# One-sequence hybrid encoder: bidirectional gated linear attention, softmax attention, convolutional feed-forward layers

A Trainium2 kernel in Tile, and a series of changes to it. Each change is traced through the code, then its result is given.

The kernel keeps the residual as eight SBUF tiles `x[c]` and runs `gla`, `ffn`, `attention` and `ffn`, each adding its result to `x[c]` and, except the last, preparing the next `Norm`. Weights are loaded into `raw` tiles and split by `act` and `dve` into high and low F32R parts, so that `mm3` sums three products in PSUM. The eight PSUM banks are shared by four tags: `acc` 2, `s` 3, `pt` 2 and `po` 1. The attention loop counts t over 32 blocks (h, j) and `LAG2` steps more: each block runs `scores`, some steps of the generator `filler` that prepares the next two query heads, then `turn` and `mix` for blocks that lie `LAG` and `LAG2` back. Semaphores follow from the reads and writes of each tile, and a tile's first write waits until its tag has a slot whose earlier tile has been accessed for the last time.

## The inputs

The reference program's inputs, by name, type and shape:

~~~text
x: float32 [1, 512, 1024]
norm_mix: float32 [2, 1024]
norm_ffn: float32 [2, 1024]
gla_w_in: float32 [1, 1024, 3104]
gla_w_gate_up_f: float32 [1, 16, 512]
gla_b_gate_f: float32 [1, 512]
gla_w_gate_up_b: float32 [1, 16, 512]
gla_b_gate_b: float32 [1, 512]
gla_norm: float32 [1, 256]
gla_w_out: float32 [1, 1024, 1024]
attn_w_qkv: float32 [1, 1024, 1536]
attn_q_norm: float32 [1, 128]
attn_k_norm: float32 [1, 128]
attn_w_out: float32 [1, 1024, 1024]
ffn_w_up: float32 [2, 1024, 5632]
ffn_w_conv: float32 [2, 3, 5632]
ffn_b_conv: float32 [2, 5632]
ffn_w_down: float32 [2, 2816, 1024]
~~~

## The kernel

This version passes the check below.

~~~python
from contextlib import ExitStack
import concourse.bass as bass
from concourse import mybir
from concourse._compat import with_exitstack
from concourse.masks import make_identity, make_lower_triangular
F32 = mybir.dt.float32
F32R = mybir.dt.float32r
U8 = mybir.dt.uint8
AF = mybir.ActivationFunctionType
ALU = mybir.AluOpType
P = 128
S = 512
D = 1024
KC = D // P
NT = S // P
EPS = 1e-6
GH, DK, DV = 4, 128, 256
CHUNK = 64
QH, HD = 8, 128
DFF = 2816
FC = DFF // P
N_PARTS = 4
SEG_BANKS = (("acc", "acc", "pt", "pt"), ("s", "s", "s", "acc"), ("acc", "pt", "pt", "s"), ("s", "s", "acc", "acc"))
HS_LAG = 1
F_STEPS = 4
NORM_ON = 'dve'
QADD = 'dve'
SUB_ON = 'dve'
FFN_MUL = 'dve'
SS_ADD = 'dve'
YADD = 'pool'
LAGS = (4, 6)
GATES = ({1: 0, 2: 1, 4: 2, 5: 3, 7: 4}, {1: 5, 2: 6, 4: 7})
PC_NORM = 0
PC_BG = PC_NORM + 32
PC_QK = PC_BG + 8
PC_N = PC_QK + 4
@with_exitstack
def hybrid_encoder_kernel(
    ctx: ExitStack,
    tc,
    xT: bass.AP,
    par: bass.AP,
    conv: bass.AP,
    gla_norm: bass.AP,
    w_gate: bass.AP,
    rope: bass.AP,
    scan_mask: bass.AP,
    w_vg: bass.AP,
    w_r: bass.AP,
    w_kq: bass.AP,
    w_gout: bass.AP,
    w_akq: bass.AP,
    w_av: bass.AP,
    w_aout: bass.AP,
    w_up: bass.AP,
    w_down: bass.AP,
    out: bass.AP,
):
    nc = tc.nc
    pe, act, dve, pool, sync = nc.tensor, nc.scalar, nc.vector, nc.gpsimd, nc.sync
    mm = pe.matmul
    cp = ctx.enter_context(tc.tile_pool(name="cp", bufs=1))
    sp = ctx.enter_context(tc.tile_pool(name="sp", bufs=1))
    pp = ctx.enter_context(tc.tile_pool(name="pp", bufs=1, space=bass.MemoryType.PSUM))
    uid = [0]
    def nm(s):
        uid[0] += 1
        return f"{s}{uid[0]}"
    PS = {"acc": 2, "s": 3, "pt": 2, "po": 1}
    def bank(tag, n):
        return pp.tile([P, S], F32, tag=tag, bufs=PS[tag], name=nm(n))
    def pair(tag, bufs, dt, n):
        return sp.tile([P, 2 * S], dt, tag=tag, bufs=bufs, name=nm(n))
    def big(dt, n):
        return pair("g", 22, dt, n)
    def tmp(tag, n, w=S):
        return sp.tile([P, w], F32, tag=tag, bufs={"u": 4, "t": 6, "sq": 3}[tag], name=nm(n))
    def tiny(w, n, tag="tiny"):
        return sp.tile([P, 8], F32, tag=tag, bufs={"tiny": 36, "tiny2": 4}[tag], name=nm(n))[:, :w]
    x = [cp.tile([P, S], F32, name=f"x{c}") for c in range(KC)]
    prm = cp.tile([P, PC_N], F32, name="prm")
    class Weights:
        def __init__(self):
            self.todo, self.made, self.raw = [], {}, {}
        def add(self, src):
            for i in range(src.shape[0]):
                self.todo += [(src, i, 0), (src, i, 1)]
        def make(self, key):
            src, i, h = key
            if h == 0 and (id(src), i) not in self.raw:
                t = sp.tile([P, 4 * S], F32, tag="raw", bufs=2, name=nm("raw"))
                sync.dma_start(t, src[i])
                self.raw[id(src), i] = t
            r = self.raw[id(src), i][:, h * 2 * S : (h + 1) * 2 * S]
            hi, lo = pair("wh", 3, F32R, "wh"), pair("wl", 3, F32R, "wl")
            self.split(hi, lo, r, 2 if src is w_vg and i < 2 else 1)
            self.made[id(src), i, h] = (hi, lo)
        def split(self, hi, lo, r, pieces):
            n = 2 * S // pieces
            for q in range(pieces):
                sl = slice(q * n, (q + 1) * n)
                act.activation(hi[:, sl], r[:, sl], AF.Copy)
                dve.tensor_tensor(lo[:, sl], r[:, sl], hi[:, sl].bitcast(F32), ALU.subtract)
        def half(self, src, n):
            key = (id(src), n // 2, n % 2)
            while key not in self.made:
                self.make(self.todo.pop(0))
            if self.todo:
                self.make(self.todo.pop(0))
            return self.made.pop(key)
    W = Weights()
    up = [w_up[i] for i in range(2)]
    down = [w_down[i] for i in range(2)]
    for a in (w_vg, w_kq, w_gout, up[0], down[0]):
        W.add(a)
    qk_order = [w_akq[i : i + 1] for i in range(w_akq.shape[0])]
    for a in qk_order[:2] + [w_av] + qk_order[2:] + [w_aout, up[1], down[1]]:
        W.add(a)
    act.dma_start(prm, par)
    raw = [sp.tile([P, 4 * S], F32, tag="raw", bufs=2, name=f"first{i}") for i in range(2)]
    for c in range(KC):
        sync.dma_start(x[c], xT[c * P : (c + 1) * P, :])
        r = slice((c % 4) * S, (c % 4 + 1) * S)
        sync.dma_start(raw[c // 4][:, r], w_vg[c // 4, :, r])
        W.raw[id(w_vg), c // 4] = raw[c // 4]
    ident = cp.tile([P, P], F32, name="ident")
    make_identity(nc, ident)
    two = tmp("u", "two")
    dve.memset(two[:, :P], 2.0 ** -5)
    dve.memset(two[:, P : 2 * P], -(2.0 ** -6))
    warm = bank("po", "warm")
    for i in range(8):
        mm(warm[:, :P], two[:, :P], two[:, P : 2 * P], start=i == 0, stop=i == 7)
    halfneg = cp.tile([P, 8], F32, name="halfneg")
    dve.tensor_copy(halfneg, warm[:, :8])
    ones = cp.tile([P, 1], F32, name="ones")
    dve.memset(ones, 1.0 / D)
    bd = cp.tile([P, 2], F32, name="bd")
    dve.memset(bd, 0.0)
    dve.memset(bd[0:64, 0:1], 1.0 / HD)
    dve.memset(bd[64:128, 1:2], 1.0 / HD)
    def rsqrt_eps(src, w, n, scale=None, tag="tiny"):
        t = tiny(w, n, tag)
        if scale is None:
            dve.tensor_scalar(t, src, EPS, None, ALU.add)
        else:
            dve.tensor_scalar(t, src, scale, EPS, ALU.mult, ALU.add)
        r = tiny(w, n, tag)
        pool.tensor_tensor(r, t, halfneg[:, :w], ALU.pow)
        return r
    def bcast_rows(cols):
        ps = bank("po", "bc")
        for j in range(NT):
            mm(ps[:, j * P : (j + 1) * P], cols[j], ident, start=True, stop=True)
        return ps
    class Norm:
        def __init__(self, idx):
            self.idx = idx
            self.ss = None
            self.hl = [None] * KC
            self.done = 0
        def chunk(self, c, late=False):
            w = prm[:, PC_NORM + self.idx * KC + c : PC_NORM + self.idx * KC + c + 1]
            t = pair("xhl", 8, F32R, "xhl")
            act.activation(t[:, :S], x[c], AF.Copy, scale=w)
            dve.scalar_tensor_tensor(t[:, S:], x[c], w, t[:, :S].bitcast(F32), ALU.mult, ALU.subtract)
            self.hl[c] = (t[:, :S], t[:, S:])
            if not late:
                self.square(c)
        def square(self, c, late=False):
            q = tmp("sq", "sq")
            act.activation(q, x[c], AF.Square)
            if self.ss is None:
                self.ss = q
            else:
                (pool if SS_ADD == 'pool' or (SS_ADD == 'mid' and late) else dve).tensor_tensor(self.ss, self.ss, q, ALU.add)
            self.done += 1
        def tokens(self):
            assert self.done == KC
            ps = bank("po", "ms")
            for j in range(NT):
                mm(ps[:, j : j + 1], self.ss[:, j * P : (j + 1) * P], ones, start=True, stop=True)
            r = rsqrt_eps(ps[:, :NT], NT, "rtok")
            self.rtok = cp.tile([P, NT], F32, name=nm("rtok"))
            dve.tensor_copy(self.rtok, r)
        def rows(self):
            b = bcast_rows([self.rtok[:, j : j + 1].to_broadcast([P, P]) for j in range(NT)])
            self.R = sp.tile([P, S], F32, tag="R", bufs=1, name=nm("R"))
            dve.tensor_copy(self.R, b)
    def mm3(ps, wh, wl, mh, ml, start, stop):
        mm(ps, wh, mh, start=start, stop=False)
        mm(ps, wh, ml, start=False, stop=False)
        mm(ps, wl, mh, start=False, stop=stop)
    def feature_steps(wh, wl, hl, ps):
        for k in range(KC):
            sl = slice(k * P, (k + 1) * P)
            mm3(ps, wh[:, sl], wl[:, sl], *hl[k], k == 0, k == KC - 1)
            yield
    def feature_tile(*a):
        for _ in feature_steps(*a):
            pass
    def token_steps(src, i0, hl, ps, width, per_half):
        for hf in range(KC // per_half):
            wh, wl = W.half(src, i0 + hf)
            for kk in range(per_half):
                k = hf * per_half + kk
                sl = slice(kk * width, (kk + 1) * width)
                for j in range(NT):
                    js = slice(j * P, (j + 1) * P)
                    xh, xl = hl[k][0][:, js], hl[k][1][:, js]
                    st, sp_ = k == 0, k == KC - 1
                    mm(ps[j][:, :width], xh, wh[:, sl], start=st, stop=False)
                    mm(ps[j][:, :width], xh, wl[:, sl], start=False, stop=False)
                    mm(ps[j][:, :width], xl, wh[:, sl], start=False, stop=sp_)
                yield
    def token_tiles(*a):
        for _ in token_steps(*a):
            pass
    def out_steps(src, hl, nxt):
        pss, ws = {}, {}
        def part(ng, ks):
            if ng not in pss:
                pss[ng] = [bank("s" if ng % 2 else "acc", "op") for _ in range(2)]
            for k in ks:
                hf, kk = divmod(k, 4)
                if (ng, hf) not in ws:
                    ws[ng, hf] = W.half(src, ng * 2 + hf)
                wh, wl = ws[ng, hf]
                for n in range(2):
                    sl = slice((kk * 2 + n) * P, (kk * 2 + n + 1) * P)
                    mm3(pss[ng][n], wh[:, sl], wl[:, sl], *hl[k], k == 0, k == KC - 1)
                yield
        def end(ng):
            for n in range(2):
                c = ng * 2 + n
                dve.tensor_tensor(x[c], x[c], pss[ng][n], ALU.add)
                if nxt is not None:
                    nxt.chunk(c)
        yield from part(0, range(6))
        yield from part(1, range(6))
        for ng in range(2):
            yield from part(ng, (6, 7))
            end(ng)
        for ng in (2, 3):
            yield from part(ng, range(KC))
            end(ng)
    def gla(norm, nxt):
        for c in range(KC):
            norm.chunk(c, late=True)
        gc = big(F32, "gconst")
        mfull = gc[:, 0 : S + 1]
        gnw = gc[:, 640 : 640 + DV]
        v = [big(F32, "v") for _ in range(NT)]
        g = [big(F32, "g") for _ in range(NT)]
        def seg(i, between=None):
            ps = [bank(tag, "vg") for tag in SEG_BANKS[i]]
            for n, _ in enumerate(token_steps(w_vg, i * 4, norm.hl, ps, S, 2)):
                if between is not None:
                    between(n)
            return ps
        def seg_out(ps, dst, h):
            for j in range(NT):
                o = dst[j][:, h * S : (h + 1) * S]
                r = norm.rtok[:, j : j + 1]
                dve.tensor_scalar(o, ps[j], r, None, ALU.mult)
        ps = seg(0)
        for c in range(KC):
            norm.square(c, True)
        norm.tokens()
        seg_out(ps, v, 0)
        sync.dma_start(mfull, scan_mask)
        sync.dma_start(gnw, gla_norm)
        smask = cp.tile([P, P], U8, name="smask")
        tri = gc[:, 896 : 896 + P]
        make_lower_triangular(nc, tri, val=1.0, diag=False)
        dve.tensor_copy(smask, tri)
        cw = cp.tile([P, 2 * 2 * FC * 4], F32, name="cw")
        rraw = sp.tile([P, KC * 32], F32, tag="sq", bufs=3, name="rraw")
        sync.dma_start(rraw, w_r)
        rwh = pair("wh", 3, F32R, "rwh")
        rwl = pair("wl", 3, F32R, "rwl")
        rv = rraw.rearrange("p (k o c) -> p k o c", k=KC, o=1).to_broadcast([P, KC, 4, 32])
        act.activation(rwh.rearrange("p (k o c) -> p k o c", k=KC, o=4), rv, AF.Copy)
        dve.tensor_tensor(rwl.rearrange("p (k o c) -> p k o c", k=KC, o=4), rv,
                          rwh.bitcast(F32).rearrange("p (k o c) -> p k o c", k=KC, o=4), ALU.subtract)
        graw = pair("xg", 1, F32, "graw") if False else sp.tile([P, 4 * S], F32, tag="raw", bufs=2, name="graw")
        for i in range(4):
            sync.dma_start(graw[i * 32 : (i + 1) * 32, : 2 * S], w_gate)
        gst = big(F32R, "gst")
        act.activation(gst, graw[:, : 2 * S], AF.Copy)
        dve.tensor_tensor(gst[64:128, :], graw[64:128, : 2 * S], gst[64:128, :].bitcast(F32), ALU.subtract)
        rp = bank("s", "rp")
        feature_tile(rwh, rwl, norm.hl, rp)
        norm.rows()
        rf = tmp("u", "rf")
        dve.tensor_tensor(rf, rp, norm.R, ALU.mult)
        rst = sp.tile([P, S], F32R, tag="u", bufs=4, name="rst")
        act.activation(rst, rf, AF.Copy)
        for lo in (32, 96):
            dve.tensor_tensor(rst[lo : lo + 32, :], rf[lo : lo + 32, :], rst[lo : lo + 32, :].bitcast(F32), ALU.subtract)
        EK, FQ, FK, DD = {}, {}, {}, {}
        act.preload_act_table_set("natural_log_exp_and_others")
        def gate(n):
                h, d = divmod(n, 2)
                z = bank("po", "z")
                col = (d * GH + h) * P
                mm(z, gst[:, col : col + P], rst, start=True, stop=True)
                b = prm[:, PC_BG + d * GH + h : PC_BG + d * GH + h + 1]
                a = tmp("u", "ga")
                act.activation(a, z, AF.Abs, bias=b)
                m = tmp("u", "gm")
                dve.tensor_scalar(m, z, b, 0.0, ALU.add, ALU.min)
                act.activation(a, a, AF.Exp, scale=-1.0)
                act.activation(a, a, AF.Ln, bias=1.0)
                pool.tensor_tensor(m, m, a, ALU.subtract)
                if d == 0:
                    dve.tensor_tensor_scan(a, mfull[:, 0:S], m, 0.0, ALU.mult, ALU.add)
                else:
                    dve.tensor_tensor_scan(a[:, ::-1], mfull[:, 1 : S + 1][:, ::-1], m[:, ::-1], 0.0,
                                           ALU.mult, ALU.add)
                e = big(F32, "ek")
                act.activation(e[:, :S], a, AF.Exp, scale=1.0 / 16)
                act.activation(e[:, S:], a, AF.Exp, scale=-1.0 / 16)
                tot = e[:, (63 if d == 0 else 0) : S : 64].rearrange("p (s o) -> p s o", o=2)
                fi, se = (0, 1) if d == 0 else (1, 0)
                fq, fk, dd = tiny(8, "fq"), tiny(8, "fk"), tiny(4, "dd")
                fq3 = fq.rearrange("p (s o) -> p s o", o=2)
                fk3 = fk.rearrange("p (s o) -> p s o", o=2)
                pool.memset(fq3[:, :, fi], 1.0)
                dve.tensor_copy(fq3[:, :, se], tot[:, :, fi])
                dve.tensor_copy(fk3[:, :, se], tot[:, :, se])
                dve.tensor_tensor(dd, tot[:, :, 0], tot[:, :, 1], ALU.mult)
                dve.tensor_copy(fk3[:, :, fi], dd)
                EK[h, d], FQ[h, d], FK[h, d], DD[h, d] = e, fq, fk, dd
        def some(at):
            return lambda n: gate(at[n]) if n in at else None
        seg_out(seg(1, some(GATES[0])), v, 1)
        seg_out(seg(2, some(GATES[1])), g, 0)
        seg_out(seg(3), g, 1)
        oh = [None] * KC
        def proj(h):
            kqt = big(F32, "kq")
            psk = bank("acc", "k")
            feature_tile(*W.half(w_kq, 2 * h), norm.hl, psk)
            dve.tensor_tensor(kqt[:, S:], psk, norm.R, ALU.mult)
            psq = bank("acc", "q")
            feature_tile(*W.half(w_kq, 2 * h + 1), norm.hl, psq)
            dve.scalar_tensor_tensor(kqt[:, :S], psq, DK ** -0.5, norm.R, ALU.mult, ALU.mult)
            return kqt
        def core(h, kqt, then):
            ends = []
            for d in range(2):
                e = EK[h, d]
                dve.tensor_tensor(e[:, :S], e[:, :S], kqt[:, :S], ALU.mult)
                dve.tensor_tensor(e[:, S:], e[:, S:], kqt[:, S:], ALU.mult)
                f = big(F32, "end")
                v3 = lambda t: t.rearrange("p (c t) -> p c t", t=CHUNK)
                bc = lambda t: t.rearrange("p (c o) -> p c o", o=1).to_broadcast([P, 8, CHUNK])
                dve.tensor_tensor(v3(f[:, :S]), v3(e[:, :S]), bc(FQ[h, d]), ALU.mult)
                pool.tensor_tensor(v3(f[:, S:]), v3(e[:, S:]), bc(FK[h, d]), ALU.mult)
                ends.append(f)
            at = tmp("t", "at")
            banks = []
            for d in range(2):
                e, f = EK[h, d], ends[d]
                b = bank("s", "in")
                for s in range(NT):
                    o = s * P
                    mm(b[:, o : o + P], e[:, S + o : S + o + P], e[:, o : o + P], start=True, stop=True)
                    ks, qs = (o, o + CHUNK) if d == 0 else (o + CHUNK, o)
                    pr = ks - o
                    mm(b[pr : pr + CHUNK, qs : qs + CHUNK], e[:, S + ks : S + ks + CHUNK],
                       f[:, qs : qs + CHUNK], start=True, stop=True)
                banks.append(b)
            act.activation(at, banks[0], AF.Copy)
            at3 = at.rearrange("p (s c) -> p s c", c=P)
            msk = smask.rearrange("p (o c) -> p o c", o=1).to_broadcast([P, NT, P])
            dve.copy_predicated(at3, msk, banks[1].rearrange("p (s c) -> p s c", c=P))
            st = {}
            hs = slice(h * DV, (h + 1) * DV)
            for d in range(2):
                f = ends[d]
                order = [0, 1, 2] if d == 0 else [3, 2, 1]
                kt = bank("pt", "kt")
                for i, s in enumerate(order):
                    pe.transpose(kt[:, i * P : (i + 1) * P], f[:, S + s * P : S + (s + 1) * P], ident)
                kts = tmp("t", "kts")
                act.activation(kts[:, : 3 * P], kt[:, : 3 * P], AF.Copy)
                sa = tmp("t", "sa")
                sb = tmp("t", "sb") if d == 0 else st["b"]
                st["b"] = sb
                step = 1 if d == 0 else -1
                kv = bank("s", "kv")
                kv2 = bank("po", "kv2")
                place = [kv[:, :DV], kv[:, DV:], kv2[:, :DV]]
                slot = [sa[:, :DV], sa[:, DV:], sb[:, d * DV : (d + 1) * DV]]
                for i, s in enumerate(order):
                    mm(place[i], kts[:, i * P : (i + 1) * P], v[s][:, hs], start=True, stop=True)
                act.activation(slot[0], place[0], AF.Copy)
                for i in (1, 2):
                    dve.scalar_tensor_tensor(slot[i], slot[i - 1], DD[h, d][:, order[i] : order[i] + 1],
                                             place[i], ALU.mult, ALU.add)
                for i, s in enumerate(order):
                    st[d, s + step] = slot[i]
            if then is not None:
                then()
            oss = tiny(4, "oss")
            og = []
            for s in range(NT):
                if s % 2 == 0:
                    bo = bank("s", "o")
                po = bo[:, (s % 2) * DV : (s % 2 + 1) * DV]
                parts = [(at[:, s * P : (s + 1) * P], v[s][:, hs])]
                for d in range(2):
                    if (d, s) in st:
                        parts.append((ends[d][:, s * P : (s + 1) * P], st[d, s]))
                for i, (l, r) in enumerate(parts):
                    mm(po, l, r, start=i == 0, stop=i == len(parts) - 1)
                og.append(po)
            for s in range(NT):
                junk = tmp("sq", "junk", DV)
                act.activation(junk, og[s], AF.Square, accum_out=oss[:, s : s + 1])
            ors = rsqrt_eps(oss, NT, "ors", 1.0 / DV)
            for s in range(NT):
                dve.scalar_tensor_tensor(g[s][:, hs], og[s], ors[:, s : s + 1], g[s][:, hs], ALU.mult, ALU.mult)
        def tail(h):
            for c in (2 * h, 2 * h + 1):
                tp = bank("pt", "tp")
                for s in range(NT):
                    pe.transpose(tp[:, s * P : (s + 1) * P], g[s][:, c * P : (c + 1) * P], ident)
                t = pair("xhl", 8, F32R, "oT")
                act.activation(t[:, :S], tp, AF.Copy)
                dve.tensor_tensor(t[:, S:], tp, t[:, :S].bitcast(F32), ALU.subtract)
                oh[c] = (t[:, :S], t[:, S:])
        kqt = proj(0)
        for j in range(NT):
            act.activation(g[j], g[j], AF.Silu)
            pool.tensor_tensor(g[j].rearrange("p (h c) -> p h c", c=DV), g[j].rearrange("p (h c) -> p h c", c=DV),
                               gnw.rearrange("p (o c) -> p o c", o=1).to_broadcast([P, GH, DV]), ALU.mult)
        for h in range(GH):
            nxtk = proj(h + 1) if h + 1 < GH else None
            core(h, kqt, (lambda: tail(h - 1)) if h else None)
            kqt = nxtk
        sync.dma_start(cw, conv)
        osteps = out_steps(w_gout, oh, nxt)
        for _ in range(12):
            next(osteps)
        tail(GH - 1)
        for _ in osteps:
            pass
        return cw
    def ffn(layer, norm, cw, nxt):
        hl = []
        for m in range(FC):
            res, pss = [], []
            for t in range(2):
                ps = bank("s" if t else "acc", "up")
                feature_tile(*W.half(up[layer], 2 * m + t), norm.hl, ps)
                pss.append(ps)
                if m == 0 and t == 0:
                    norm.tokens()
                elif m == 0:
                    norm.rows()
            for t in range(2):
                ps = pss[t]
                cc = ((layer * 2 + t) * FC + m) * 4
                w = lambda i: cw[:, cc + i : cc + i + 1]
                u = tmp("u", "u")
                dve.tensor_tensor(u, ps, norm.R, ALU.mult)
                y = tmp("t", "y")
                act.activation(y, u, AF.Identity, scale=w(1), bias=w(3))
                dve.scalar_tensor_tensor(y[:, 1:], u[:, : S - 1], w(0), y[:, 1:], ALU.mult, ALU.add)
                dve.scalar_tensor_tensor(y[:, : S - 1], u[:, 1:], w(2), y[:, : S - 1], ALU.mult, ALU.add)
                res.append(y)
            act.activation(res[1], res[1], AF.Silu)
            (pool if FFN_MUL == 'pool' else dve).tensor_tensor(res[0], res[0], res[1], ALU.mult)
            t = big(F32R, "gu")
            act.activation(t[:, :S], res[0], AF.Copy)
            dve.tensor_tensor(t[:, S:], res[0], t[:, :S].bitcast(F32), ALU.subtract)
            hl.append((t[:, :S], t[:, S:]))
        cur = None
        for c in range(KC):
            ps = bank("acc", "dn")
            for k in range(FC):
                u = c * FC + k
                if u % 8 == 0:
                    cur = W.half(down[layer], u // 8)
                sl = slice((u % 8) * P, (u % 8 + 1) * P)
                mm3(ps, cur[0][:, sl], cur[1][:, sl], *hl[k], k == 0, k == FC - 1)
            dve.tensor_tensor(x[c], x[c], ps, ALU.add)
            if nxt is not None:
                nxt.chunk(c)
            else:
                sync.dma_start(out[c * P : (c + 1) * P, :], x[c])
    def attention(norm, nxt):
        act.preload_act_table_set("natural_log_exp_and_others")
        cs = big(F32, "rope")
        sync.dma_start(cs, rope)
        cos, sin = cs[:, :S], cs[:, S:]
        r2 = cp.tile([P, NT], F32, name="r2")
        def scale_tok(sq, extra, keep):
            ps = bank("pt", "hs")
            for j in range(NT):
                mm(ps[:, 2 * j : 2 * j + 2], sq[:, j * P : (j + 1) * P], bd, start=True, stop=True)
            t = tiny(8, "hs", "tiny2")
            t3 = t.rearrange("p (j e) -> p j e", e=2)
            bc = lambda a: a.rearrange("p (j o) -> p j o", o=1).to_broadcast([P, NT, 2])
            dve.tensor_tensor(t3, ps[:, :8].rearrange("p (j e) -> p j e", e=2), bc(r2), ALU.mult)
            r = rsqrt_eps(t, 8, "hr", tag="tiny2")
            o = cp.tile([P, 8], F32, name=nm(keep))
            dve.scalar_tensor_tensor(o.rearrange("p (j e) -> p j e", e=2), r.rearrange("p (j e) -> p j e", e=2),
                                     extra, bc(norm.rtok), ALU.mult, ALU.mult)
            return o
        def roped(i, wcol, extra, keep, tag="acc"):
            pa, pb = bank(tag, "A"), bank(tag, "B")
            yield from feature_steps(*W.half(qk_order[i], 0), norm.hl, pa)
            yield from feature_steps(*W.half(qk_order[i], 1), norm.hl, pb)
            qa, qb = tmp("sq", "qa"), tmp("sq", "qb")
            act.activation(qa, pa, AF.Square)
            act.activation(qb, pb, AF.Square)
            (pool if QADD == 'pool' else dve).tensor_tensor(qa, qa, qb, ALU.add)
            for _ in range(HS_LAG):
                yield
            sc = scale_tok(qa, extra, keep)
            wa, wb = prm[:, wcol : wcol + 1], prm[:, wcol + 1 : wcol + 2]
            t = [tmp("u", "rt") for _ in range(4)]
            for dst, src, w, tab in ((t[0], pa, wa, cos), (t[1], pb, wb, sin), (t[2], pa, wa, sin), (t[3], pb, wb, cos)):
                dve.scalar_tensor_tensor(dst, src, w, tab, ALU.mult, ALU.mult)
                if tag == "acc" and keep == "qsc":
                    yield
            res = []
            for e in range(2):
                r = slice(64 * e, 64 * e + 64)
                y = tmp("t", "ry")
                (pool if SUB_ON == 'pool' else dve).tensor_tensor(y[0:64, :], t[0][r, :], t[1][r, :], ALU.subtract)
                (pool if YADD == 'pool' else dve).tensor_tensor(y[64:128, :], t[2][r, :], t[3][r, :], ALU.add)
                res.append(y)
                if tag == "acc" and keep == "qsc":
                    yield
            return res, sc
        def split(y, tile_):
            act.activation(tile_[:, :S], y, AF.Copy)
            dve.tensor_tensor(tile_[:, S:], y, tile_[:, :S].bitcast(F32), ALU.subtract)
        def whole(gen):
            while True:
                try:
                    next(gen)
                except StopIteration as e:
                    return e.value
        def kpair():
            ky, ksc = yield from roped(0, PC_QK + 2, 1.0, "ksc")
            kk = []
            for e in range(2):
                if e == 0:
                    yield
                ps = bcast_rows([ksc[:, 2 * j + e : 2 * j + e + 1].to_broadcast([P, P]) for j in range(NT)])
                dve.tensor_tensor(ky[e], ky[e], ps, ALU.mult)
                t = big(F32R, "k")
                split(ky[e], t)
                kk.append(t)
            return kk
        heads = {}
        def qpair(i, tag="acc"):
            ys, sc = yield from roped(1 + i, PC_QK, HD ** -0.5, "qsc", tag)
            for e in range(2):
                t = big(F32R, "q")
                split(ys[e], t)
                if tag == "acc" and e == 0:
                    yield
                heads[2 * i + e] = (t, sc, e)
        def run(gen, n):
            for _ in range(n):
                next(gen)
        kg, qg = kpair(), qpair(0, "s")
        run(kg, 16)
        norm.tokens()
        dve.tensor_tensor(r2, norm.rtok, norm.rtok, ALU.mult)
        run(qg, 4)
        run(kg, 1)
        run(qg, 2)
        run(kg, 1)
        run(qg, 8)
        kk = whole(kg)
        run(qg, 2)
        ps = [bank("acc" if j < 2 else "pt", "av") for j in range(NT)]
        vg2 = token_steps(w_av, 0, norm.hl, ps, 2 * HD, 4)
        run(vg2, 4)
        whole(qg)
        whole(vg2)
        vh, vl = big(F32R, "vh"), big(F32R, "vl")
        for j in range(NT):
            sl = slice(j * 256, (j + 1) * 256)
            act.activation(vh[:, sl], ps[j][:, :256], AF.Copy, scale=norm.rtok[:, j : j + 1])
            dve.scalar_tensor_tensor(vl[:, sl], ps[j][:, :256], norm.rtok[:, j : j + 1], vh[:, sl].bitcast(F32),
                                     ALU.mult, ALU.subtract)
        oh = [None] * QH
        probs, pts, pos = {}, {}, {}
        def scores(h, j):
            qt, sc, e = heads[h]
            kt = kk[h // 4]
            js = slice(j * P, (j + 1) * P)
            s = bank("s", "s")
            mm3(s, qt[:, js], qt[:, S + j * P : S + (j + 1) * P], kt[:, :S], kt[:, S:], True, True)
            scj = sc[:, 2 * j + e : 2 * j + e + 1]
            mx, nb, sm, rc = (tiny(1, n) for n in ("mx", "nb", "sm", "rc"))
            dve.reduce_max(mx, s, axis=mybir.AxisListType.X)
            dve.tensor_scalar(nb, mx, scj, -1.0, ALU.mult, ALU.mult)
            p = tmp("t", "p")
            act.activation(p, s, AF.Exp, scale=scj, bias=nb, accum_out=sm)
            dve.reciprocal(rc, sm)
            if NORM_ON == "act" or NORM_ON == "mix" and j % 2:
                act.activation(p, p, AF.Copy, scale=rc)
            elif NORM_ON in ("dve", "mix"):
                dve.tensor_scalar(p, p, rc, None, ALU.mult)
            else:
                pool.tensor_scalar(p, p, rc, 1.0, ALU.mult, ALU.mult)
            probs[h, j] = p
        def turn(h, j):
            hf, i = divmod(j, 2)
            if i == 0:
                pts[h, hf] = tuple(big(F32R, n).rearrange("p (k q) -> p k q", q=256) for n in ("pth", "ptl"))
            ph3, pl3 = pts[h, hf]
            p = probs.pop((h, j))
            tp = bank("pt", "pt")
            for k in range(NT):
                pe.transpose(tp[:, k * P : (k + 1) * P], p[:, k * P : (k + 1) * P], ident)
            isl = slice(i * P, (i + 1) * P)
            tp3 = tp.rearrange("p (k q) -> p k q", q=P)
            act.activation(ph3[:, :, isl], tp3, AF.Copy)
            dve.tensor_tensor(pl3[:, :, isl], tp3, ph3[:, :, isl].bitcast(F32), ALU.subtract)
        def mix(h, hf):
            ph3, pl3 = pts.pop((h, hf))
            vo = (h // 4) * HD
            if hf == 0:
                pos[h] = bank("po", "po")
            dst = pos[h][:, hf * 256 : (hf + 1) * 256]
            for k in range(NT):
                vsl = slice(k * 256 + vo, k * 256 + vo + HD)
                mm3(dst, vh[:, vsl], vl[:, vsl], ph3[:, k, :], pl3[:, k, :], k == 0, k == NT - 1)
            if hf == 1:
                t = big(F32R, "oT") if h < 4 else pair("xhl", 8, F32R, "oT")
                split(pos[h], t)
                oh[h] = (t[:, :S], t[:, S:])
        LAG, LAG2 = LAGS
        early = 0
        blocks = [(h, j) for h in range(QH) for j in range(NT)]
        filler = qpair(1)
        osteps = out_steps(w_aout, oh, nxt)
        for t in range(len(blocks) + LAG2):
            if t < len(blocks):
                h, j = blocks[t]
                if j == 0 and h % 2 == 0 and h:
                    whole(filler)
                    filler = qpair(h // 2 + 1) if h < 6 else None
                scores(h, j)
                if filler is not None:
                    for _ in range(F_STEPS):
                        next(filler, None)
            if LAG <= t < len(blocks) + LAG:
                turn(*blocks[t - LAG])
            if t >= LAG2:
                h, j = blocks[t - LAG2]
                if j % 2 == 1:
                    mix(h, j // 2)
                    if h == 5 and j == 3:
                        early = 12
            if t >= len(blocks) - 1 and early:
                n = min(early, 3)
                run(osteps, n)
                early -= n
        run(osteps, early)
        whole(osteps)
    norms = [Norm(i) for i in range(4)]
    nxt = lambda i: norms[i] if i < N_PARTS else None
    cw = gla(norms[0], nxt(1))
    if N_PARTS > 1:
        ffn(0, norms[1], cw, nxt(2))
    if N_PARTS > 2:
        attention(norms[2], nxt(3))
    if N_PARTS > 3:
        ffn(1, norms[3], cw, None)
    else:
        for c in range(KC):
            sync.dma_start(out[c * P : (c + 1) * P, :], x[c])
def _layout(inputs):
    import numpy as np
    i = {k: np.asarray(v) for k, v in inputs.items()}
    con = np.ascontiguousarray
    a = {}
    a["xT"] = con(i["x"][0].T)
    fm = lambda w: w.reshape(-1, P).T
    q, k = i["attn_q_norm"][0], i["attn_k_norm"][0]
    dup = lambda w: np.concatenate([w, w])[:, None]
    a["par"] = con(np.concatenate(
        [fm(i["norm_mix"][0]), fm(i["norm_ffn"][0]), fm(i["norm_mix"][1]), fm(i["norm_ffn"][1]),
         fm(i["gla_b_gate_f"][0]), fm(i["gla_b_gate_b"][0]),
         dup(q[:64]), dup(q[64:]), dup(k[:64]), dup(k[64:])], axis=1))
    cv = np.concatenate([i["ffn_w_conv"], i["ffn_b_conv"][:, None, :]], axis=1)
    a["conv"] = con(cv.reshape(2, 4, 2 * FC, P).transpose(3, 0, 2, 1).reshape(P, -1))
    a["gla_norm"] = con(np.broadcast_to(i["gla_norm"][0], (P, DV)))
    wg = np.zeros((32, 1024), np.float32)
    wg[:16, :512] = i["gla_w_gate_up_f"][0]
    wg[16:, 512:] = i["gla_w_gate_up_b"][0]
    a["w_gate"] = wg
    inv = (10000.0 ** (-np.arange(32) / 32)).astype(np.float32)
    row = np.repeat(np.arange(8, dtype=np.float32), 64)
    col = np.tile(np.arange(64, dtype=np.float32), 8)
    ang = np.concatenate([row[:, None] * inv, col[:, None] * inv], axis=1).T.astype(np.float64)
    ang = np.concatenate([ang, ang])
    a["rope"] = con(np.concatenate([np.cos(ang), np.sin(ang)], axis=1).astype(np.float32))
    sm = np.ones((P, S + 1), np.float32)
    sm[:, ::CHUNK] = 0.0
    a["scan_mask"] = sm
    w = i["gla_w_in"][0]
    ks = lambda m: m.reshape(m.shape[0] // P, P, -1)
    vg = ks(w[:, 1024:3072]).reshape(2, 4, P, 4, S)
    a["w_vg"] = con(vg.transpose(3, 0, 2, 1, 4).reshape(8, P, 4 * S))
    a["w_r"] = con(ks(w[:, 3072:]).transpose(1, 0, 2).reshape(P, KC * 32))
    qk = ks(w[:, :1024]).reshape(KC, P, 2, GH, P)[:, :, ::-1]
    a["w_kq"] = con(qk.transpose(3, 1, 2, 0, 4).reshape(GH, P, 4 * S))
    def outw(m):
        return con(ks(m).reshape(KC, P, 4, 2, P).transpose(2, 1, 0, 3, 4).reshape(4, P, 4 * S))
    a["w_gout"] = outw(i["gla_w_out"][0])
    w = i["attn_w_qkv"][0]
    def halves(m):
        n = m.shape[1] // 256
        t = m.reshape(KC, P, n, 2, 2, 64)
        return t.transpose(2, 1, 4, 0, 3, 5).reshape(n, P, 4 * S)
    a["w_akq"] = con(np.concatenate([halves(w[:, 1024:1280]), halves(w[:, :1024])]))
    a["w_av"] = con(ks(w[:, 1280:]).transpose(1, 0, 2).reshape(1, P, 4 * S))
    a["w_aout"] = outw(i["attn_w_out"][0])
    up = i["ffn_w_up"].reshape(2, KC, P, 2, FC, P)
    a["w_up"] = con(up.transpose(0, 4, 2, 3, 1, 5).reshape(2, FC, P, 4 * S))
    dn = i["ffn_w_down"].reshape(2, FC, P, KC, P)
    dn = dn.transpose(0, 3, 1, 2, 4).reshape(2, KC * FC // 16, 16, P, P)
    a["w_down"] = con(dn.transpose(0, 1, 3, 2, 4).reshape(2, -1, P, 4 * S))
    return a
def kernel(**inputs):
    import numpy as _np
    import concourse.bacc as _bacc
    import concourse.tile as _tile
    from concourse import mybir as _mybir
    from concourse.bass_utils import run_bass_kernel_spmd as _run
    nc = _bacc.Bacc("TRN2", target_bir_lowering=False, num_devices=1)
    arrays, args = {}, {}
    for name, a in _layout(inputs).items():
        arrays[f"in_{name}_dram"] = a
        args[name] = nc.dram_tensor(f"in_{name}_dram", a.shape, _mybir.dt.from_np(a.dtype), kind="ExternalInput").ap()
    args["out"] = nc.dram_tensor("out_0_dram", (D, S), _mybir.dt.from_np(_np.dtype("float32")), kind="ExternalOutput").ap()
    with _tile.TileContext(nc) as tc:
        hybrid_encoder_kernel(tc, **args)
    r = _run(nc, [arrays], core_ids=[0])
    return _np.ascontiguousarray(r.results[0]["out_0_dram"].T)[None]
~~~

## The check

Each version is built for the chip and then run in the instruction-level simulator with its race detector on. The run must end, and the outputs must be finite and agree with the reference within bounds. A version can fail by a data race (a PSUM bank conflict among them), a semaphore race, a deadlock, NaN or inf, wrong values, a read of memory that it has not written, or a refusal by the build. The simulator fills memory that was never written with NaN and refuses most reads of bytes that still belong to an earlier tile. Tile gives a tile its slot at its first write; tiles of one tag take their slots in the order in which the code first writes them, while other ready work may be reordered; a deadlock over slots is found when the kernel is built.

## Change 1, to the kernel above

~~~diff
--- before.py
+++ after.py
@@ -609,12 +609,7 @@
             p = tmp("t", "p")
             act.activation(p, s, AF.Exp, scale=scj, bias=nb, accum_out=sm)
             dve.reciprocal(rc, sm)
-            if NORM_ON == "act" or NORM_ON == "mix" and j % 2:
-                act.activation(p, p, AF.Copy, scale=rc)
-            elif NORM_ON in ("dve", "mix"):
-                dve.tensor_scalar(p, p, rc, None, ALU.mult)
-            else:
-                pool.tensor_scalar(p, p, rc, 1.0, ALU.mult, ALU.mult)
+            pool.tensor_scalar(p, p, rc, 1.0, ALU.mult, ALU.mult)
             probs[h, j] = p
         def turn(h, j):
             hf, i = divmod(j, 2)
@@ -642,7 +637,7 @@
                 t = big(F32R, "oT") if h < 4 else pair("xhl", 8, F32R, "oT")
                 split(pos[h], t)
                 oh[h] = (t[:, :S], t[:, S:])
-        LAG, LAG2 = LAGS
+        LAG, LAG2 = 3, 5
         early = 0
         blocks = [(h, j) for h in range(QH) for j in range(NT)]
         filler = qpair(1)
@@ -655,7 +650,7 @@
                     filler = qpair(h // 2 + 1) if h < 6 else None
                 scores(h, j)
                 if filler is not None:
-                    for _ in range(F_STEPS):
+                    for _ in range(4):
                         next(filler, None)
             if LAG <= t < len(blocks) + LAG:
                 turn(*blocks[t - LAG])
~~~

The change always normalises the softmax tile `p` on `pool`, sets the lags of `turn` and `mix` to 3 and 5, and writes the filler step count as a literal 4. Two things are to be checked: whether the six `t` slots serve every live `p` and `ry` tile in first-write order without a cyclic wait, and whether the first twelve `osteps` read only `oh` entries already set by `mix`.

`scores` writes one `p` per block and `turn` reads it three blocks later, so four `p` tiles are live before each `turn`. A filler takes 25 `next` calls: 16 for the two `feature_steps`, one `HS_LAG` yield, four for the `rt` products, calls 22 and 23 for the `ry` tiles, 24 and 25 for their `split`. At four per block both `ry` tiles are written in the sixth block, after its `p`: 4 + 2 = 6 live. That block then splits one `ry` and turns one `p`, so the seventh starts with 3 + 1 and adds one. Each slot is freed by a reader coded before the write that needs it, so no wait closes on itself. `pool.tensor_scalar` rewrites `p` in place and takes no slot.

`mix(5, 1)` runs at t = 23 + 5 = 28 and is followed by `early = 12`. Three steps run at each of t = 31 to 34. They are `part(0, range(6))` and `part(1, range(6))`, which read `hl[0]` to `hl[5]`, all set by t = 28. `oh[6]` and `oh[7]` are read in `whole(osteps)`, after `mix(7, 1)` at t = 36.

Verdict: it passes the check.

Result: the version passed the check.

## Change 2, on top of change 1

~~~diff
--- before.py
+++ after.py
@@ -20,16 +20,9 @@
 DFF = 2816
 FC = DFF // P
 N_PARTS = 4
-SEG_BANKS = (("acc", "acc", "pt", "pt"), ("s", "s", "s", "acc"), ("acc", "pt", "pt", "s"), ("s", "s", "acc", "acc"))
 HS_LAG = 1
-F_STEPS = 4
-NORM_ON = 'dve'
-QADD = 'dve'
-SUB_ON = 'dve'
-FFN_MUL = 'dve'
-SS_ADD = 'dve'
-YADD = 'pool'
-LAGS = (4, 6)
+F_STEPS = 5
+LAGS = (3, 5)
 GATES = ({1: 0, 2: 1, 4: 2, 5: 3, 7: 4}, {1: 5, 2: 6, 4: 7})
 PC_NORM = 0
 PC_BG = PC_NORM + 32
@@ -168,13 +161,13 @@
             self.hl[c] = (t[:, :S], t[:, S:])
             if not late:
                 self.square(c)
-        def square(self, c, late=False):
+        def square(self, c):
             q = tmp("sq", "sq")
             act.activation(q, x[c], AF.Square)
             if self.ss is None:
                 self.ss = q
             else:
-                (pool if SS_ADD == 'pool' or (SS_ADD == 'mid' and late) else dve).tensor_tensor(self.ss, self.ss, q, ALU.add)
+                pool.tensor_tensor(self.ss, self.ss, q, ALU.add)
             self.done += 1
         def tokens(self):
             assert self.done == KC
@@ -254,7 +247,7 @@
         v = [big(F32, "v") for _ in range(NT)]
         g = [big(F32, "g") for _ in range(NT)]
         def seg(i, between=None):
-            ps = [bank(tag, "vg") for tag in SEG_BANKS[i]]
+            ps = [bank("acc" if j < 2 else "pt", "vg") for j in range(NT)]
             for n, _ in enumerate(token_steps(w_vg, i * 4, norm.hl, ps, S, 2)):
                 if between is not None:
                     between(n)
@@ -266,7 +259,7 @@
                 dve.tensor_scalar(o, ps[j], r, None, ALU.mult)
         ps = seg(0)
         for c in range(KC):
-            norm.square(c, True)
+            norm.square(c)
         norm.tokens()
         seg_out(ps, v, 0)
         sync.dma_start(mfull, scan_mask)
@@ -303,7 +296,7 @@
         act.preload_act_table_set("natural_log_exp_and_others")
         def gate(n):
                 h, d = divmod(n, 2)
-                z = bank("po", "z")
+                z = bank("s", "z")
                 col = (d * GH + h) * P
                 mm(z, gst[:, col : col + P], rst, start=True, stop=True)
                 b = prm[:, PC_BG + d * GH + h : PC_BG + d * GH + h + 1]
@@ -377,6 +370,8 @@
             at3 = at.rearrange("p (s c) -> p s c", c=P)
             msk = smask.rearrange("p (o c) -> p o c", o=1).to_broadcast([P, NT, P])
             dve.copy_predicated(at3, msk, banks[1].rearrange("p (s c) -> p s c", c=P))
+            if then is not None:
+                then()
             st = {}
             hs = slice(h * DV, (h + 1) * DV)
             for d in range(2):
@@ -403,8 +398,6 @@
                                              place[i], ALU.mult, ALU.add)
                 for i, s in enumerate(order):
                     st[d, s + step] = slot[i]
-            if then is not None:
-                then()
             oss = tiny(4, "oss")
             og = []
             for s in range(NT):
@@ -474,7 +467,7 @@
                 dve.scalar_tensor_tensor(y[:, : S - 1], u[:, 1:], w(2), y[:, : S - 1], ALU.mult, ALU.add)
                 res.append(y)
             act.activation(res[1], res[1], AF.Silu)
-            (pool if FFN_MUL == 'pool' else dve).tensor_tensor(res[0], res[0], res[1], ALU.mult)
+            pool.tensor_tensor(res[0], res[0], res[1], ALU.mult)
             t = big(F32R, "gu")
             act.activation(t[:, :S], res[0], AF.Copy)
             dve.tensor_tensor(t[:, S:], res[0], t[:, :S].bitcast(F32), ALU.subtract)
@@ -507,7 +500,7 @@
             t3 = t.rearrange("p (j e) -> p j e", e=2)
             bc = lambda a: a.rearrange("p (j o) -> p j o", o=1).to_broadcast([P, NT, 2])
             dve.tensor_tensor(t3, ps[:, :8].rearrange("p (j e) -> p j e", e=2), bc(r2), ALU.mult)
-            r = rsqrt_eps(t, 8, "hr", tag="tiny2")
+            r = rsqrt_eps(t, 8, "hr")
             o = cp.tile([P, 8], F32, name=nm(keep))
             dve.scalar_tensor_tensor(o.rearrange("p (j e) -> p j e", e=2), r.rearrange("p (j e) -> p j e", e=2),
                                      extra, bc(norm.rtok), ALU.mult, ALU.mult)
@@ -519,7 +512,7 @@
             qa, qb = tmp("sq", "qa"), tmp("sq", "qb")
             act.activation(qa, pa, AF.Square)
             act.activation(qb, pb, AF.Square)
-            (pool if QADD == 'pool' else dve).tensor_tensor(qa, qa, qb, ALU.add)
+            pool.tensor_tensor(qa, qa, qb, ALU.add)
             for _ in range(HS_LAG):
                 yield
             sc = scale_tok(qa, extra, keep)
@@ -533,8 +526,8 @@
             for e in range(2):
                 r = slice(64 * e, 64 * e + 64)
                 y = tmp("t", "ry")
-                (pool if SUB_ON == 'pool' else dve).tensor_tensor(y[0:64, :], t[0][r, :], t[1][r, :], ALU.subtract)
-                (pool if YADD == 'pool' else dve).tensor_tensor(y[64:128, :], t[2][r, :], t[3][r, :], ALU.add)
+                dve.tensor_tensor(y[0:64, :], t[0][r, :], t[1][r, :], ALU.subtract)
+                pool.tensor_tensor(y[64:128, :], t[2][r, :], t[3][r, :], ALU.add)
                 res.append(y)
                 if tag == "acc" and keep == "qsc":
                     yield
@@ -637,7 +630,7 @@
                 t = big(F32R, "oT") if h < 4 else pair("xhl", 8, F32R, "oT")
                 split(pos[h], t)
                 oh[h] = (t[:, :S], t[:, S:])
-        LAG, LAG2 = 3, 5
+        LAG, LAG2 = LAGS
         early = 0
         blocks = [(h, j) for h in range(QH) for j in range(NT)]
         filler = qpair(1)
@@ -650,7 +643,7 @@
                     filler = qpair(h // 2 + 1) if h < 6 else None
                 scores(h, j)
                 if filler is not None:
-                    for _ in range(4):
+                    for _ in range(F_STEPS):
                         next(filler, None)
             if LAG <= t < len(blocks) + LAG:
                 turn(*blocks[t - LAG])
~~~

The change fixes several engine choices to `pool`, sets `F_STEPS` to 5, rearranges the `seg` and `z` banks, puts `rsqrt_eps` tiles for `hr` in `tiny`, and runs `then()` before the state loop. Two things are to be checked: whether `tail` can release its `pt` banks, given its `xhl` needs, without waiting on work behind `kt`, and whether `tiny` slots free in first-write order around `hr`.

In `core(1)`, `tail(0)` fills both `pt` banks with `tp`, and each drains into an `oT` of tag `xhl`. All eight `xhl` slots hold `norm.hl`, whose last reader is `proj(3)`, coded after `core(1)`. So `kt` waits for `tp`, and `tp` for `proj(3)`. `proj(3)` needs `acc` banks, `W.half`, `norm.R` and one `kq` of tag `g`. `core` uses no `acc` and no `W.half`, and its only `g` tiles, two `end`, are written before `then()`. Slots used are four `v`, four `g`, six `ek`, two `end` and two `kq`: 18 of 22. `proj(3)` therefore runs while `kt` waits, and frees all eight.

`hr` takes two `tiny` tiles, both read before `scale_tok` returns; `mx`, `nb`, `sm` and `rc` are all read inside `scores`. In code order attention keeps at most four of 36 live. The `hs` bank ahead of `hr` sits in `pt`, which every `turn` empties. For `qpair(0)` it waits for the `av` banks; `vh` and `vl` drain those behind `q` tiles that read `ry`, never `sc`.

Verdict: it passes the check.

Result: the version passed the check.

## Change 3, on top of change 2

~~~diff
--- before.py
+++ after.py
@@ -493,14 +493,14 @@
         cos, sin = cs[:, :S], cs[:, S:]
         r2 = cp.tile([P, NT], F32, name="r2")
         def scale_tok(sq, extra, keep):
-            ps = bank("pt", "hs")
+            ps = bank("po", "hs")
             for j in range(NT):
                 mm(ps[:, 2 * j : 2 * j + 2], sq[:, j * P : (j + 1) * P], bd, start=True, stop=True)
-            t = tiny(8, "hs", "tiny2")
+            t = tiny(8, "hs")
             t3 = t.rearrange("p (j e) -> p j e", e=2)
             bc = lambda a: a.rearrange("p (j o) -> p j o", o=1).to_broadcast([P, NT, 2])
             dve.tensor_tensor(t3, ps[:, :8].rearrange("p (j e) -> p j e", e=2), bc(r2), ALU.mult)
-            r = rsqrt_eps(t, 8, "hr")
+            r = rsqrt_eps(t, 8, "hr", tag="tiny2")
             o = cp.tile([P, 8], F32, name=nm(keep))
             dve.scalar_tensor_tensor(o.rearrange("p (j e) -> p j e", e=2), r.rearrange("p (j e) -> p j e", e=2),
                                      extra, bc(norm.rtok), ALU.mult, ALU.mult)
~~~

The change moves the `hs` bank from `pt` to `po`, puts the `hs` scratch tile in `tiny`, and puts the `rsqrt_eps` tiles for `hr` in `tiny2`. Two things are to be checked: whether four `tiny2` slots suffice for successive `rsqrt_eps` calls, and whether `pos[h]` can leave `po` without waiting on `tiny`, `t` or `g` tiles first written after `hs`.

`tiny2` now serves only the two tiles of `rsqrt_eps` for `hr`. `t` is read by the `pow` and `r` by the write of `o`, both before `scale_tok` returns, so two of four slots are in use at a time. That place holds.

`mix(1, 0)` writes `pos[1]` at t = 10, and `split` in `mix(1, 1)` drains it at t = 12. The filler begun at t = 8 takes five steps per block, so its 18th `next`, with `hs`, falls at t = 11. `po` has one bank, and `hs` waits for `split`.

`split` writes `oT`, tag `g`. Calls 21 to 25 run at t = 12 before `mix`, so two `q` tiles of tag `g` must be written first. They read the `ry` tiles, tag `t`, which come behind the `p` of `scores(3, 0)`, written earlier at t = 12. That `p` needs `nb`, which needs `mx`, tag `tiny`. `mx` comes behind the `hs` scratch of t = 11, now also `tiny`, and the scratch reads the `hs` bank. `hs` waits for `pos[1]`, and `pos[1]` waits, through `g`, `t` and `tiny`, for `hs`.

Verdict: it deadlocks.

Result: the version deadlocked.

~~~text
DeadlockException: Deadlock detected!
Tile hs877_5095 (needed by I-5096, InstMatmult from kernel.py::498) is waiting for a slot of tag 'po' of pool 'pp' (bufs=1); all of that tag's slots are held by po868_5060.
Tile s918_5230 (needed by I-5231, InstMatmult from kernel.py::185) is waiting for a slot of tag 's' of pool 'pp' (bufs=3); all of that tag's slots are held by s889_5124, s901_5173, s910_5196.
Tile rt972_5438 (needed by I-5442, InstTensorScalarPtr from kernel.py::522) is waiting for a slot of tag 'u' of pool 'sp' (bufs=4); all of that tag's slots are held by rt882_5108, rt883_5109, rt884_5110, rt885_5111.
Tile raw1119_6058 (needed by I-6059, InstDMACopy from kernel.py::86) is waiting for a slot of tag 'raw' of pool 'sp' (bufs=2); all of that tag's slots are held by raw1091_5867, raw1103_5944.
[cut]
~~~

## Change 4, on top of change 2

~~~diff
--- before.py
+++ after.py
@@ -20,8 +20,11 @@
 DFF = 2816
 FC = DFF // P
 N_PARTS = 4
-HS_LAG = 1
-F_STEPS = 5
+SEG_BANKS = (("acc", "acc", "pt", "pt"), ("s", "s", "s", "acc"), ("acc", "pt", "pt", "s"), ("s", "s", "acc", "acc"))
+HS_LAG = 3
+F_STEPS = 6
+NORM_ON = 'dve'
+QADD = 'dve'
 LAGS = (3, 5)
 GATES = ({1: 0, 2: 1, 4: 2, 5: 3, 7: 4}, {1: 5, 2: 6, 4: 7})
 PC_NORM = 0
@@ -247,7 +250,7 @@
         v = [big(F32, "v") for _ in range(NT)]
         g = [big(F32, "g") for _ in range(NT)]
         def seg(i, between=None):
-            ps = [bank("acc" if j < 2 else "pt", "vg") for j in range(NT)]
+            ps = [bank(tag, "vg") for tag in SEG_BANKS[i]]
             for n, _ in enumerate(token_steps(w_vg, i * 4, norm.hl, ps, S, 2)):
                 if between is not None:
                     between(n)
@@ -283,7 +286,7 @@
         gst = big(F32R, "gst")
         act.activation(gst, graw[:, : 2 * S], AF.Copy)
         dve.tensor_tensor(gst[64:128, :], graw[64:128, : 2 * S], gst[64:128, :].bitcast(F32), ALU.subtract)
-        rp = bank("s", "rp")
+        rp = bank("po", "rp")
         feature_tile(rwh, rwl, norm.hl, rp)
         norm.rows()
         rf = tmp("u", "rf")
@@ -296,7 +299,7 @@
         act.preload_act_table_set("natural_log_exp_and_others")
         def gate(n):
                 h, d = divmod(n, 2)
-                z = bank("s", "z")
+                z = bank("po", "z")
                 col = (d * GH + h) * P
                 mm(z, gst[:, col : col + P], rst, start=True, stop=True)
                 b = prm[:, PC_BG + d * GH + h : PC_BG + d * GH + h + 1]
@@ -370,8 +373,6 @@
             at3 = at.rearrange("p (s c) -> p s c", c=P)
             msk = smask.rearrange("p (o c) -> p o c", o=1).to_broadcast([P, NT, P])
             dve.copy_predicated(at3, msk, banks[1].rearrange("p (s c) -> p s c", c=P))
-            if then is not None:
-                then()
             st = {}
             hs = slice(h * DV, (h + 1) * DV)
             for d in range(2):
@@ -398,6 +399,8 @@
                                              place[i], ALU.mult, ALU.add)
                 for i, s in enumerate(order):
                     st[d, s + step] = slot[i]
+            if then is not None:
+                then()
             oss = tiny(4, "oss")
             og = []
             for s in range(NT):
@@ -500,7 +503,7 @@
             t3 = t.rearrange("p (j e) -> p j e", e=2)
             bc = lambda a: a.rearrange("p (j o) -> p j o", o=1).to_broadcast([P, NT, 2])
             dve.tensor_tensor(t3, ps[:, :8].rearrange("p (j e) -> p j e", e=2), bc(r2), ALU.mult)
-            r = rsqrt_eps(t, 8, "hr")
+            r = rsqrt_eps(t, 8, "hr", tag="tiny2")
             o = cp.tile([P, 8], F32, name=nm(keep))
             dve.scalar_tensor_tensor(o.rearrange("p (j e) -> p j e", e=2), r.rearrange("p (j e) -> p j e", e=2),
                                      extra, bc(norm.rtok), ALU.mult, ALU.mult)
@@ -512,7 +515,7 @@
             qa, qb = tmp("sq", "qa"), tmp("sq", "qb")
             act.activation(qa, pa, AF.Square)
             act.activation(qb, pb, AF.Square)
-            pool.tensor_tensor(qa, qa, qb, ALU.add)
+            (pool if QADD == 'pool' else dve).tensor_tensor(qa, qa, qb, ALU.add)
             for _ in range(HS_LAG):
                 yield
             sc = scale_tok(qa, extra, keep)
@@ -602,7 +605,12 @@
             p = tmp("t", "p")
             act.activation(p, s, AF.Exp, scale=scj, bias=nb, accum_out=sm)
             dve.reciprocal(rc, sm)
-            pool.tensor_scalar(p, p, rc, 1.0, ALU.mult, ALU.mult)
+            if NORM_ON == "act":
+                act.activation(p, p, AF.Copy, scale=rc)
+            elif NORM_ON == "dve":
+                dve.tensor_scalar(p, p, rc, None, ALU.mult)
+            else:
+                pool.tensor_scalar(p, p, rc, 1.0, ALU.mult, ALU.mult)
             probs[h, j] = p
         def turn(h, j):
             hf, i = divmod(j, 2)
~~~

The change restores `SEG_BANKS`, moves `rp` and `z` to `po`, runs `then()` after the state loop, raises `HS_LAG` and `F_STEPS`, moves two operations to `dve`, and puts `hr` in `tiny2`. Two things are to be checked: whether each `seg` gets its banks without waiting on its own later work, and whether the `po` bank can serve both `rp` and the `bc` tile of `norm.rows()` before `rf` is formed.

`seg(0)` takes two `acc` and two `pt`, `seg(1)` three `s` and one `acc`, `seg(2)` one `acc`, two `pt` and one `s`, `seg(3)` two `s` and two `acc`. The tags hold 2, 3 and 2 banks for `acc`, `s` and `pt`. `seg_out` reads all four banks of one segment before the next `seg` is coded, and `z` now sits in `po`. No segment asks for more banks than its tags have, so this place holds.

`po` has one bank. `feature_tile(rwh, rwl, norm.hl, rp)` writes `rp` into it, and the only reader of `rp` is `dve.tensor_tensor(rf, rp, norm.R, ALU.mult)`. Between the two stands `norm.rows()`, whose `bcast_rows` asks for `bank("po", "bc")` and whose `dve.tensor_copy(self.R, b)` fills `norm.R` from it.

The circle has three steps. `bc` waits for the bank that `rp` holds. `rp` is released after `rf`, and `rf` needs `norm.R`. `norm.R` is copied from `bc`. `rp` is written first in code order, so two tiles must be live in a tag of one slot, and neither can move.

Verdict: it deadlocks.

Result: the version deadlocked.

~~~text
DeadlockException: Deadlock detected!
Tile bc51_364 (needed by I-365, InstMatmult from kernel.py::151) is waiting for a slot of tag 'po' of pool 'pp' (bufs=1); all of that tag's slots are held by rp50_339.
Tile raw157_950 (needed by I-951, InstDMACopy from kernel.py::89) is waiting for a slot of tag 'raw' of pool 'sp' (bufs=2); all of that tag's slots are held by raw144_826, raw149_884.
Tile wh147_856 (needed by I-858, InstActivation from kernel.py::99) is waiting for a slot of tag 'wh' of pool 'sp' (bufs=3); all of that tag's slots are held by wh136_762, wh142_798, wh145_828.
Tile vg141_797 (needed by I-811, InstMatmult from kernel.py::209) is waiting for a slot of tag 'acc' of pool 'pp' (bufs=2); all of that tag's slots are held by vg103_607, vg140_796.
[cut]
~~~

## Change 5, on top of change 2

~~~diff
--- before.py
+++ after.py
@@ -69,8 +69,9 @@
         return pair("g", 22, dt, n)
     def tmp(tag, n, w=S):
         return sp.tile([P, w], F32, tag=tag, bufs={"u": 4, "t": 6, "sq": 3}[tag], name=nm(n))
-    def tiny(w, n, tag="tiny"):
-        return sp.tile([P, 8], F32, tag=tag, bufs={"tiny": 36, "tiny2": 4}[tag], name=nm(n))[:, :w]
+    def tiny(w, n):
+        return sp.tile([P, w], F32, tag="tiny", bufs=24, name=nm(n), padded_shape=None) if False else sp.tile(
+            [P, 8], F32, tag="tiny", bufs=40, name=nm(n))[:, :w]
     x = [cp.tile([P, S], F32, name=f"x{c}") for c in range(KC)]
     prm = cp.tile([P, PC_N], F32, name="prm")
     class Weights:
@@ -133,13 +134,13 @@
     dve.memset(bd, 0.0)
     dve.memset(bd[0:64, 0:1], 1.0 / HD)
     dve.memset(bd[64:128, 1:2], 1.0 / HD)
-    def rsqrt_eps(src, w, n, scale=None, tag="tiny"):
-        t = tiny(w, n, tag)
+    def rsqrt_eps(src, w, n, scale=None):
+        t = tiny(w, n)
         if scale is None:
             dve.tensor_scalar(t, src, EPS, None, ALU.add)
         else:
             dve.tensor_scalar(t, src, scale, EPS, ALU.mult, ALU.add)
-        r = tiny(w, n, tag)
+        r = tiny(w, n)
         pool.tensor_tensor(r, t, halfneg[:, :w], ALU.pow)
         return r
     def bcast_rows(cols):
@@ -493,10 +494,10 @@
         cos, sin = cs[:, :S], cs[:, S:]
         r2 = cp.tile([P, NT], F32, name="r2")
         def scale_tok(sq, extra, keep):
-            ps = bank("pt", "hs")
+            ps = bank("po", "hs")
             for j in range(NT):
                 mm(ps[:, 2 * j : 2 * j + 2], sq[:, j * P : (j + 1) * P], bd, start=True, stop=True)
-            t = tiny(8, "hs", "tiny2")
+            t = tiny(8, "hs")
             t3 = t.rearrange("p (j e) -> p j e", e=2)
             bc = lambda a: a.rearrange("p (j o) -> p j o", o=1).to_broadcast([P, NT, 2])
             dve.tensor_tensor(t3, ps[:, :8].rearrange("p (j e) -> p j e", e=2), bc(r2), ALU.mult)
~~~

The change merges `tiny2` into one 40-slot `tiny` tag and moves the `hs` bank of `scale_tok` from `pt` to `po`, keeping five filler steps per block. Two things are to be checked: whether `mix` can finish with `pos[h]` and free `po` without needing tiles whose first writes follow `hs`, and whether 40 `tiny` slots cover the gate factors and everything allocated while they live.

`F_STEPS` is 5 and `LAGS` is (3, 5). `mix(1, 0)` writes `pos[1]` at t = 10, and `mix(1, 1)` drains it at t = 12. The filler begun at t = 8 makes its 18th `next` at t = 11, where `scale_tok` first writes `hs`, now in `po`. The tag has one bank, so `hs` waits for `pos[1]`.

At t = 12 the code order is `scores(3, 0)`, filler calls 21 to 25, `turn`, `mix(1, 1)`. Calls 24 and 25 write two `q` tiles, tag `g`, ahead of the `oT` into which `split` drains `pos[1]`. Each `q` reads a `ry`, tag `t`, which follows the `p` of `scores(3, 0)`. That `p` needs `nb`, and `nb` needs `mx`, tag `tiny`. `mx` follows the `hs` scratch, which reads the waiting bank. So `oT` waits for `q`, `q` for `ry`, `ry` for `p`, `p` for `mx`, `mx` for `hs`, and `hs` for `oT`.

The count of `tiny` is no obstacle: 24 gate factors plus three tiles in `core` make 27 of 40. The order inside the tag is what binds, and free slots do not lift it.

Verdict: it deadlocks.

Result: the version deadlocked.

~~~text
DeadlockException: Deadlock detected!
Tile hs877_5095 (needed by I-5096, InstMatmult from kernel.py::499) is waiting for a slot of tag 'po' of pool 'pp' (bufs=1); all of that tag's slots are held by po868_5060.
Tile s918_5230 (needed by I-5231, InstMatmult from kernel.py::186) is waiting for a slot of tag 's' of pool 'pp' (bufs=3); all of that tag's slots are held by s889_5124, s901_5173, s910_5196.
Tile rt972_5438 (needed by I-5442, InstTensorScalarPtr from kernel.py::523) is waiting for a slot of tag 'u' of pool 'sp' (bufs=4); all of that tag's slots are held by rt882_5108, rt883_5109, rt884_5110, rt885_5111.
Tile raw1119_6058 (needed by I-6059, InstDMACopy from kernel.py::87) is waiting for a slot of tag 'raw' of pool 'sp' (bufs=2); all of that tag's slots are held by raw1091_5867, raw1103_5944.
[cut]
~~~
